# A change to a kernel

A Trainium2 kernel in raw Bass. Each change is traced through the code before it is run; then its result is given, and at the end why.

## The inputs

From the reference program:

~~~python
D_MODEL = 1024
BATCH = 1
SEQ = 512
DEPTH = 1
HEAD_DIM = 64
RWKV_WIDTH = D_MODEL // 2
RWKV_HEADS = RWKV_WIDTH // HEAD_DIM
DECAY_LORA = 64
ICLR_LORA = 64
RWKV_GN_EPS = 64e-5
NSA_WIDTH = D_MODEL // 4
NSA_HEADS = NSA_WIDTH // HEAD_DIM
N_BRANCH = 3
CMP_BLOCK = 32
CMP_STRIDE = 16
SEL_BLOCK = 64
SEL_TOPK = 16
WINDOW = 512
MEM_LEN = 256
MEM_WIDTH = D_MODEL // 4
MEM_HEADS = 4
MEM_HEAD_DIM = MEM_WIDTH // MEM_HEADS
MIX_WIDTH = RWKV_WIDTH + NSA_WIDTH + MEM_WIDTH
ROPE_THETA = 500000.0
ROPE_DIM = HEAD_DIM // 4
Q_BLOCK = 128
NORM_EPS = 1e-6
NEG_INF = -1e30
FORCE_SCORE = 1e4
RWKV_SIZES = (RWKV_WIDTH, RWKV_WIDTH, RWKV_WIDTH, RWKV_WIDTH, DECAY_LORA, ICLR_LORA)
NSA_SIZES = (NSA_WIDTH, NSA_WIDTH, NSA_HEADS * N_BRANCH) + (HEAD_DIM,) * 6
MEM_SIZES = (MEM_WIDTH, MEM_WIDTH)
RWKV_COLS = sum(RWKV_SIZES)
NSA_COLS = sum(NSA_SIZES)
MEM_COLS = sum(MEM_SIZES)
IN_COLS = RWKV_COLS + NSA_COLS + MEM_COLS
DEPTH_2 = 2
N_MIXERS = 2
N_HGRN_LAYERS = DEPTH_2 // 2
def setup_inputs(seed=0):
    out = dict(first_inputs(seed))
    for name, value in second_inputs(seed + 1).items():
        if name != "x":
            out[name + "_2"] = value
    return out
def setup_inputs(seed=0):
    import zlib
    import numpy as np
    out = dict(_drawn_inputs(seed))
    spreads = {}
    factors = {'rwkv_w_up': 8.0,
     'rwkv_k_k': 4.885,
     'rwkv_k_a': 3.099,
     'rwkv_ln_w': 4.143,
     'rwkv_ln_b': 8.0,
     'nsa_gate_b': 6.118,
     'nsa_out_g': 4.246,
     'mem_norm_g': 2.758,
     'mem_out_g': 4.009,
     'att_g_cq_2': 8.0,
     'att_w_iq_2': 3.383,
     'att_g_ik_2': 8.0,
     'att_b_ik_2': 8.0,
     'hgrn_lb_logits_2': 4.644,
     'hgrn_g_norm_2': 8.0}
    for name, (base, spread) in spreads.items():
        noise = np.random.default_rng([zlib.crc32(name.encode()), seed]).standard_normal(out[name].shape)
        drawn = base * np.exp(spread * noise) if base else spread * noise
        out[name] = jnp.asarray(drawn.astype(out[name].dtype))
    for name, factor in factors.items():
        out[name] = (out[name] * factor).astype(out[name].dtype)
    return out
~~~

## The kernel

This version passes the check below. Parts that the changes do not touch are left out, as marked.

~~~python
from contextlib import ExitStack
import numpy as np
import concourse.bass as bass
from concourse import mybir
F32 = mybir.dt.float32
F32R = mybir.dt.float32r
I32 = mybir.dt.int32
ALU = mybir.AluOpType
ACT = mybir.ActivationFunctionType
AX = mybir.AxisListType
P = 128
T = 512
QT = T // P
D = 1024
KT = D // P
HALVES = slice(0, 64), slice(64, P)
M = 256
HD = 64
# ... lines 19 to 22 left out
PR_R, PR_K, PR_V, PR_G, PR_WA = 0, 4, 8, 12, 16
PN_Q, PN_G, PN_C, PN_S, PN_W, PM_Q, PM_G = 17, 19, 21, 22, 23, 24, 26
# ... lines 25 to 32 left out
    at, plan = 0, {}
# ... lines 34 to 39 left out
PLAN, SLABS = stream_plan()
# ... lines 41 to 50 left out
class Ctx:
    def __init__(self, nc, ctx, aps):
        self.nc, self.ctx, self.a = nc, ctx, aps
        self.stage_sems = []
        self.bank = [ctx.enter_context(nc.psum_tensor(f"bank{i}", [P, T], F32)) for i in range(8)]
        self.ring = self.sb("ring", [P, RING, KT, P])
        self.slab_ready = [nc.alloc_semaphore(f"slab_ready{i}") for i in range(RING)]
        self.slab_cast = nc.alloc_semaphore("slab_cast")
        self.slab_split = nc.alloc_semaphore("slab_split")
        self.slab_done = nc.alloc_semaphore("slab_done")
    def sb(self, name, shape, dt=F32):
        return self.ctx.enter_context(self.nc.sbuf_tensor(name, shape, dt))
    def sem(self, name):
        self.stage_sems.append(self.nc.alloc_semaphore(name))
        return self.stage_sems[-1]
# ... lines 66 to 94 left out
    def cast_slab(self, act, n, i=0):
        act.wait_ge(self.slab_ready[n % RING], 16 * (n // RING + 1) + i * 16)
        if n >= self.held:
            act.wait_ge(self.slab_done, n - self.held + 1 + i * RING)
        act.activation(self.parts[:, self.place_of(n), 0, :, :], self.ring[:, n % RING, :, :], ACT.Copy).then_inc(self.slab_cast, 1)
    def split_slab(self, dve, n, i=0):
        dve.wait_ge(self.slab_cast, n + 1 + i * RING)
        dve.tensor_tensor(self.parts[:, self.place_of(n), 1, :, :], self.ring[:, n % RING, :, :],
                          self.parts[:, self.place_of(n), 0, :, :].bitcast(F32), ALU.subtract).then_inc(self.slab_split, 1)
# ... lines 104 to 118 left out
    for _ in range(n):
        pe.matmul(bank[:, 0:2 * P], con(c, "ident"), c.cst[:, 0:2, :], start=True, stop=True)
class TileParts:
    def __init__(self, c, tag, src, hi, lo):
        self.src, self.hi, self.lo = src, hi, lo
        self.cast, self.split = c.sem(f"{tag}_cast"), c.sem(f"{tag}_split")
    def scalar(self, act, k):
        act.activation(self.hi[:, k, :], self.src[:, k, :], ACT.Copy).then_inc(self.cast, 1)
    def vector(self, dve, k):
        dve.wait_ge(self.cast, k + 1)
        dve.tensor_tensor(self.lo[:, k, :], self.src[:, k, :], self.hi[:, k, :].bitcast(F32), ALU.subtract).then_inc(self.split, 1)
# ... lines 130 to 142 left out
def open_dense(c, parts, slab, act=None, dve=None):
# ... lines 144 to 154 left out
class Chain:
    def __init__(self, eng, sem):
        self.eng, self.sem, self.n = eng, sem, 0
    def link(self, ins):
        self.n += 1
        ins.then_inc(self.sem, 1)
        self.eng.wait_ge(self.sem, self.n)
def alloc(c):
# ... lines 163 to 165 left out
    c.cos = c.sb("cos", [P, T])
    c.sin = c.sb("sin", [P, T])
# ... lines 168 to 176 left out
    c.eps = c.sb("eps", [P, 4])
    shapes = dict(h=[P, KT, T], y=[P, KT, T], big=[P, HG_TILES, T], work=[P, 31 * T])
    with ExitStack() as plain:
        c.h, c.y, c.big, c.work = (plain.enter_context(c.nc.sbuf_tensor(n, s, F32)) for n, s in shapes.items())
# ... lines 181 to 183 left out
    c.maskf = c.big[:, 31, :]
    c.reset_in = c.nc.alloc_semaphore("reset_in")
def vec(c, name, m=0):
    j = VECS[name] + m
    return c.vecs[:, j:j + 1]
def con(c, name):
    return c.cst[:, CB[name], :]
def wk(c, at, *shape):
    n = int(np.prod(shape))
    v = c.work[:, at:at + n]
    if len(shape) == 1:
        return v
    names = "abcd"[:len(shape)]
    return v.rearrange(f"p ({' '.join(names)}) -> p {' '.join(names)}", **dict(zip(names[1:], shape[1:])))
# ... lines 198 to 203 left out
CH = 64
# ... lines 205 to 208 left out
def rwkv_rkv(c):
    return wk(c, 16 * T, 4, T)
def stage_in(c):
# ... lines 212 to 220 left out
    loaded, mem_loaded, consts, reset_in = c.sem("in_loaded"), c.sem("in_mem_loaded"), c.sem("in_consts"), c.sem("in_reset")
    squares, stats, roots, inverses = (c.sem(f"in_{n}") for n in ("squares", "stats", "roots", "inverses"))
    memh_ready, h_ready, mem_done, mem_out = (c.sem(f"in_{n}") for n in ("memh_ready", "h_ready", "mem_done", "mem_out"))
    gl_done, gl_out, scaled, omu_ready = (c.sem(f"in_{n}") for n in ("gl_done", "gl_out", "scaled", "omu_ready"))
    free = [c.sem(f"in_free{i}") for i in range(RING)]
    n_mem = PLAN["mem"]
    tables = 5
    ar, bk = rwkv_views(c)
    rkv = iclr = rwkv_rkv(c)
    n, excl, cum = (c.big[:, t:t + 4, :] for t in (17, 21, 25))
    tmp, inv = c.big[:, 29, :], c.big[:, 31, :]
    sig = [wk(c, (20 + m) * T, T) for m in range(3)] + [c.big[:, 30, :]]
    r, k, vv, wa = (c.big[:, t:t + 4, :] for t in (PR_R, PR_K, PR_V, PR_WA))
    sq_out, sums_made, root_out, inv_out, spread, n_out = (c.sem(f"rp_{x}") for x in
# ... lines 235 to 242 left out
    with nc.Block() as block:
# ... lines 244 to 337 left out
        def _(pe):
# ... lines 339 to 354 left out
            def key_spread(m):
# ... lines 356 to 359 left out
                pe.matmul(spread_banks[m % 2][:, :], con(c, "pick")[at, :], inv[at, :], start=True, stop=True,
                          tile_position=(32 * m, 0)).then_inc(spread, 1)
# ... lines 362 to 368 left out
            def bonus(m):
# ... lines 370 to 372 left out
                pe.matmul(rk_banks[m % 2][:, :], con(c, "blk"), iclr[:, m, :], start=True, stop=True).then_inc(rk_made, 1)
# ... lines 374 to 434 left out
        def _(dve):
            ch = Chain(dve, chain_s)
            dve.wait_ge(loaded, 16 * tables)
# ... lines 438 to 443 left out
            dve.wait_ge(norm.spread, 1)
# ... lines 445 to 448 left out
            def shift(i):
# ... lines 450 to 452 left out
                dve.wait_ge(scaled, i + 1)
                dve.scalar_tensor_tensor(c.big[:, t, 1:T], c.bank[i % RING][:, 0:T - 1], vec(c, "mu", t), c.big[:, t, 1:T],
                                         ALU.mult, ALU.add).then_inc(free[i % RING], 1)
            def key(m):
                dve.wait_ge(spread, m + 1)
# ... lines 458 to 475 left out
            def bonus_out(m):
                dve.wait_ge(rk_made, m + 1)
                dve.tensor_tensor(rkv[:, m, :], rk_banks[m % 2][:, :], vv[:, m, :], ALU.mult).then_inc(y_out, 1)
            for i in range(RW_HEAD):
                shift(i)
                if i == 2:
                    dve.wait_ge(roots, 1)
                    dve.reciprocal(root_m, root_m).then_inc(inverses, 1)
# ... lines 484 to 491 left out
                if i == 6:
                    dve.wait_ge(root_out, 1)
                    ch.link(dve.tensor_scalar(inv, inv, 1e-12, None, ALU.max))
                    dve.reciprocal(inv, inv).then_inc(inv_out, 1)
# ... lines 496 to 520 left out
def rwkv_levels():
    order = [(("ga", 0), ("gb", 0), ("ma", 0), ("mb", 0), ("vt", 0), ("bt", 0), ("et", 1), ("uy", 2)),
             (("p1", 0), ("x", 1), ("p1t", 0), ("xt", 1), ("sa", 2)),
             (("p2", 0), ("x2t", 1), ("p2t", 0), ("r2", 0), ("y", 2), ("st", 2)),
             (("p3t", 0), ("v1", 1), ("r3", 0), ("yt", 2)),
# ... lines 526 to 528 left out
        for names in order:
            levels.append([(n, s - lag) for n, lag in names if 0 <= s - lag < NCH and (n, s - lag) != ("st", NCH - 1)])
    return levels
DENSE_BANK = 5
# ... lines 533 to 538 stand in the diff
    flat = lambda x: x.rearrange("p a b -> p (a b)")
    gm = [flat(c.h[:, 2 * i:2 * i + 2, :]).rearrange("p (h t) -> p h t", h=8) for i in range(3)]
    w = c.h[:, 6, :]
    sv = [wk(c, 10240 + T * i, T) for i in range(3)]
    bt = [wk(c, 11776 + T * i, T) for i in range(3)]
    names = ("du", "dl", "ou", "r", "pa", "pat", "pb", "pbt", "et")
    buf = dict(zip(names, [c.big[:, i, :] for i in (*range(8), 28)]))
    u, ysb, st = (wk(c, 14336 + T * i, T) for i in range(3))
    yt = c.y[:, 0:4, :]
# ... lines 548 to 555 left out
    out_at, turn, before, held = {}, {}, {}, {}
    counts = {"dve": 0, "act": 0}
    for key in steps:
# ... lines 559 to 565 left out
        else:
            b = sum(1 for k2 in turn if k2[0] not in ("uy", "y")) % DENSE_BANK
            turn[key] = b
            before[key] = held.get(b)
# ... lines 570 to 576 stand in the diff
        e, n = out_at[key]
        eng.wait_ge(dve_out if e == "dve" else act_out, n)
    def need_made(eng, key):
        eng.wait_ge(made, made_at[key])
    def rows(ch):
        return HALVES[ch % 2]
    def heads(x, ch, h):
        return x[rows(ch), h * HD:(h + 1) * HD]
    def h8(x, ch):
        return x[rows(ch), :].rearrange("p (h t) -> p h t", h=8)
    def halves(key):
        return [bank(key)[HD * i:HD * i + HD, 0:4 * HD].rearrange("p (h t) -> p h t", h=4) for i in range(2)]
    def by_parity(x, at):
        v = x[at, :].rearrange("p (h t) -> p h t", h=8)
        return v[:, 0:8:2, :], v[:, 1:8:2, :]
# ... lines 592 to 598 stand in the diff
                for key in keys:
                    if before.get(key):
                        need(pe, *before[key])
            def each(*products):
# ... lines 603 to 634 left out
            def turned(ch):
                room(("vt", ch))
                for m in range(4):
                    at = (PR_V + m) * T + (ch - 1) * CH
                    src = c.big[:, :, :].rearrange("p a b -> p (a b)")[:, at:at + P]
# ... lines 640 to 794 left out
        def _(pool):
            mask = lambda n, at: con(c, n)[at, at].unsqueeze(1).to_broadcast([HD, 8, HD])
            b = buf
            for s in range(NCH + 2):
                if s < NCH:
# ... lines 800 to 808 left out
                    pool.tensor_tensor(h8(b["ou"], s), q, mask("omask_u", HALVES[0]), ALU.mult).then_inc(pool_in, 1)
                    pool.wait_ge(pool_in, 3 * s + 1)
                    pool.tensor_tensor(h8(b["r"], s), h8(b["du"], s), mask("ident", rows(s)), ALU.add).then_inc(pool_in, 1)
# ... lines 812 to 817 left out
                        ins = pool.tensor_scalar(pcb[:, m * P:(m + 1) * P], con(c, "blk"), c.pc[:, m, s - 2:s - 1], None, ALU.mult)
                    ins.then_inc(pool_p, 1)
        @block.vector
        def _(dve):
# ... lines 822 to 831 left out
            for key in steps:
# ... lines 833 to 836 left out
                if name in ("ga", "gb"):
                    odd = name == "gb"
                    ins = dve.tensor_tensor(gm[ch % 3][:, odd:8:2, :], bank(key)[:, :].rearrange("p (h t) -> p h t", h=4),
                                            con(c, "gmask").unsqueeze(1).to_broadcast([P, 4, P]), ALU.mult)
                elif name in ("ma", "mb"):
                    odd = name == "mb"
# ... lines 843 to 859 left out
                elif name == "st":
# ... lines 861 to 863 left out
                    else:
                        need(dve, "st", ch - 1)
                        dve.tensor_tensor(st, bank(key)[:, :], st, ALU.add).then_inc(half, 1)
                        dve.wait_ge(half, ch)
# ... lines 868 to 871 left out
class Unit:
    def __init__(self, q, k, keys, mask, vals, keep=None):
        self.q, self.k, self.keys, self.mask, self.vals, self.keep = q, k, keys, mask, vals, keep
        self.parts = [(j * P, min(P, keys - j * P)) for j in range((keys + P - 1) // P)]
class Attend:
    SCORES, OUT = (0, 1, 2), (6, 7)
    WEIGHTS, TURNS = 5, 4
    TURN, SUM = 3, 4
    def __init__(self, c, tag, units, at, group, finishes, fill=None, turned=(3, 4, 5), aside=None, scale=HD ** -0.5):
        self.c, self.units, self.group, self.finishes, self.scale = c, units, group, finishes, scale
        self.fill, self.banks, self.aside = fill or {}, turned, aside
        sem = lambda n: c.sem(f"{tag}_{n}")
        self.scored, self.maxed, self.exped, self.kept = sem("scored"), sem("maxed"), sem("exped"), sem("kept")
        self.turned, self.copied = sem("turned"), sem("copied")
        self.summed, self.finished, self.chain = sem("summed"), sem("finished"), sem("chain")
        self.e = [wk(c, at + i * T, T) for i in range(self.WEIGHTS)]
        self.t = [wk(c, at + (self.WEIGHTS + i) * T, T) for i in range(self.TURNS)]
        n = len(units)
        self.low, self.den, self.inv = (wk(c, at + 9 * T, 3, 128)[:, i, 0:n] for i in range(3))
        self.kept_to = [sum(1 for u in units[:i + 1] if u.keep is not None) for i in range(n)]
        self.link = None
# ... lines 893 to 899 left out
    def tensor_turn(self, pe, n):
        c, units = self.c, self.units
# ... lines 902 to 931 left out
    def scalar_turn(self, act, n):
        units = self.units
# ... lines 934 to 947 left out
    def vector_turn(self, dve, n):
        units = self.units
        if self.link is None:
            self.link = Chain(dve, self.chain)
        ch = self.link
# ... lines 953 to 959 left out
        if 0 <= n - 1 < len(units) and units[n - 1].keep is not None:
            e = self.weights(n - 1)
            dve.wait_ge(self.exped, n)
            dve.tensor_tensor_reduce(e, e, units[n - 1].keep, 1.0, 0.0, ALU.mult, ALU.add, self.den[:, n - 1:n]).then_inc(self.kept, 1)
        if 0 <= n - self.SUM < len(units) and (n - self.SUM + 1) % self.group == 0:
            i, g = n - self.SUM, (n - self.SUM) // self.group
            self.wait_weights(dve, i)
            den, inv = (x[:, i + 1 - self.group:i + 1] for x in (self.den, self.inv))
            if units[i].keep is not None:
                ch.link(dve.tensor_scalar(den, den, 1e-30, None, ALU.max))
            ch.link(dve.reciprocal(inv, den))
            dve.wait_ge(self.summed, i + 1)
            pv = self.c.bank[self.OUT[g % 2]][:, 0:self.group * HD].rearrange("p (h d) -> p h d", d=HD)
            self.finishes[g](dve, ch, pv, inv).then_inc(self.finished, 1)
    def turns(self):
        return range(len(self.units) + self.SUM)
NC = (T - 32) // 16 + 1
def nsa_padded(c):
# ... lines 978 to 1113 stand in the diff
    y_out = c.sem("na_y_out")
    tmp = wk(c, 15616, 4, HD)
    units, finishes = [], []
    def spread(x):
        return x.unsqueeze(2).to_broadcast([P, 4, HD])
    def gated(q, b):
        def finish(dve, ch, pv, inv):
            g, dst = coef[:, (q * 3 + b) * 4:(q * 3 + b) * 4 + 4], out[:, q, 0:4, :]
            ch.link(dve.tensor_tensor(g, inv, c.gate[:, q, :].rearrange("p (h b) -> p h b", b=3)[:, :, b], ALU.mult))
            if b == 0:
                return dve.tensor_tensor(dst, pv, spread(g), ALU.mult)
# ... lines 1125 to 1127 left out
    def plain(q):
        def finish(dve, ch, pv, inv):
            return dve.tensor_tensor(out[:, q, 4:8, :], pv, spread(inv), ALU.mult)
        return finish
    for q in range(QT):
        cols, keys = slice(q * P, (q + 1) * P), (q + 1) * P
        causal = c.maskf[:, (QT - 1 - q) * P:T]
        sel, win = ((x[:, 0:keys], odd[:, i, 0:keys]) for i, x in enumerate((ks, kw)))
        units += [Unit(c.big[:, PN_Q + h // 2, cols], kc[:, h % 2, :], NC, cmask[:, 0, q, :], [vc[0:NC, :]], keep=cmask[:, 1, q, :])
                  for h in range(4)]
        units += [Unit(qr[:, h // 2, cols], sel[h % 2], keys, causal, [vs[:, j, :] for j in range(q + 1)]) for h in range(4)]
        units += [Unit(c.big[:, PM_Q + h // 2, cols], km[:, h % 2, h // 2, :], M, c.maskf[:, 0:M],
# ... lines 1140 to 1148 stand in the diff
        def _(sp):
            c.load_slabs(sp, PLAN["out"] + RING, PLAN["out"] + MIX_TILES)
        @block.tensor
        def _(pe):
            for n in at.turns():
                at.tensor_turn(pe, n)
            for q in range(QT):
                pe.wait_ge(o_sem, 4 + q)
                for m in range(4):
                    mm = pe.transpose(c.bank[q][:, m * P:(m + 1) * P],
                                      out[:, q, 2 * m:2 * m + 2, :].rearrange("p h d -> p (h d)"), con(c, "ident"))
# ... lines 1160 to 1176 stand in the diff
            dve.tensor_tensor(flat(sq), out, out, ALU.mult).then_inc(o_sem, 1)
            dve.wait_ge(o_sem, 1)
            dve.tensor_reduce(ssq, sq.rearrange("p q (h d) -> p (q h) d", d=HD), AX.X, ALU.add).then_inc(o_sem, 1)
            dve.wait_ge(root, 1)
            dve.reciprocal(ssq, ssq).then_inc(o_sem, 1)
            dve.wait_ge(o_sem, 3)
            for q in range(QT):
                dve.tensor_tensor(out[:, q, :, :], out[:, q, :, :], ssq[:, 8 * q:8 * q + 8].unsqueeze(2).to_broadcast([P, 8, HD]),
                                  ALU.mult).then_inc(o_sem, 1)
            for q in range(QT):
                dve.wait_ge(turned, q + 1)
                for m in range(4):
                    g = vec(c, "nsa_g", m) if m < 2 else vec(c, "mem_g", m - 2)
# ... lines 1190 to 1200 stand in the diff
    def turn_of(self, n):
        m, x = divmod(n - self.FIRST, self.EVERY)
        return (m, x) if 0 <= m < MIX_TILES and x < self.SPAN else None
    def tensor(self, pe, n):
        if self.turn_of(n) is None:
            return
        c = self.c
        m, x = self.turn_of(n)
        slab, last = self.slab + m // 2, 3 * self.HALF - 1
        if x == 0 and m % 2 == 0:
            c.slab_wait(pe, slab)
            if m:
# ... lines 1213 to 1218 stand in the diff
                self.y.wait(pe, k)
            w, y = c.slab_parts(slab, m % 2 * self.HALF + k), self.y.tile(k)
            mm = pe.matmul(c.bank[self.BANK][:, :], w[part // 2], y[part % 2], start=d == 0, stop=d == last, skip_group_check=True)
# ... lines 1222 to 1246 stand in the diff
            dve.tensor_tensor(c.x[:, m, :], c.x[:, m, :], c.bank[self.BANK][:, :], ALU.add)\
               .then_inc(c.slab_done if m % 2 else self.added, 1)
ALPHA = 4 ** 0.25
def wait_tile(eng, added, m):
# ... lines 1251 to 1254 left out
class Norm:
    def __init__(self, c, tag, squares, at, kind, g, b=None, eps=1):
        self.squares = squares
        self.c, self.kind, self.g, self.b, self.eps = c, kind, g, b, eps
        sem = lambda n: c.sem(f"{tag}_{n}")
        self.sq_out, self.sums, self.root, self.small = sem("sq_out"), sem("sums"), sem("root"), sem("small")
        self.spread, self.chain = sem("spread"), sem("norm_chain")
        self.x_added, self.sq_added = sem("x_added"), sem("sq_added")
        self.acc = wk(c, at * T, 2, T)
        self.st = wk(c, 0, 8, QT)
    def scalar_square(self, act, added, m):
        wait_tile(act, added, m)
        act.activation(self.squares[:, m, :], self.c.x[:, m, :], ACT.Square).then_inc(self.sq_out, 1)
    def pool(self, pool):
        for m in range(1, KT - 1):
            pool.wait_ge(self.sq_out, m + 1)
# ... lines 1271 to 1281 left out
    def tensor(self, pe, added):
# ... lines 1283 to 1299 left out
        pe.wait_ge(self.sq_out, KT)
        sums(c.bank[1], self.squares[:, KT - 1, :], False).then_inc(self.sums, 1)
        warm(c, pe, c.bank[4], 4)
        pe.wait_ge(self.small, 1)
        for j, row in enumerate((4, 5)[:2 if self.kind == "ln" else 1]):
# ... lines 1305 to 1307 left out
            mm.then_inc(self.spread, 1)
    def scalar(self, act, ahead=None):
        c, st = self.c, self.st
        act.wait_ge(self.root, 1)
        act.activation(st[:, 3, :], st[:, 2, :], ACT.Sqrt, bias=c.eps[:, self.eps:self.eps + 1]).then_inc(self.root, 1)
        if ahead:
            for n in range(PARTS):
                c.cast_slab(act, ahead + n)
    def vector(self, dve, ahead=None):
        c, st = self.c, self.st
        ch = Chain(dve, self.chain)
        dve.wait_ge(self.sums, 1)
        if self.kind == "ln":
            ch.link(dve.tensor_scalar(st[:, 0, :], c.bank[0][:, 0:QT], 1.0 / D, None, ALU.mult))
            ch.link(dve.tensor_tensor(st[:, 1, :], st[:, 0, :], st[:, 0, :], ALU.mult))
            dve.wait_ge(self.sums, 2)
            dve.scalar_tensor_tensor(st[:, 2, :], c.bank[1][:, 0:QT], 1.0 / D, st[:, 1, :], ALU.mult, ALU.subtract)\
               .then_inc(self.root, 1)
        else:
            dve.tensor_scalar(st[:, 2, :], c.bank[1][:, 0:QT], 1.0 / D, None, ALU.mult).then_inc(self.root, 1)
        dve.wait_ge(self.root, 2)
        ins = dve.reciprocal(st[:, 4, :], st[:, 3, :])
        if self.kind == "ln":
            ch.link(ins)
            ins = dve.scalar_tensor_tensor(st[:, 5, :], st[:, 0, :], -1.0, st[:, 4, :], ALU.mult, ALU.mult)
        ins.then_inc(self.small, 1)
        if ahead:
            for n in range(PARTS):
                c.split_slab(dve, ahead + n)
class Apply:
    def __init__(self, c, tag, parts=True):
        self.c, self.n, self.parts = c, c.norm, parts
        self.scaled, self.normed, self.final, self.split = (c.sem(f"{tag}_{n}") for n in ("scaled", "normed", "final", "split"))
        self.cast = c.sem(f"{tag}_x_cast")
    def vector(self, dve):
        c, n = self.c, self.n
        if n.kind == "rms":
            for k in range(KT):
                dve.scalar_tensor_tensor(c.x[:, k, :], c.x[:, k, :], vec(c, n.g[0], n.g[1] + k), c.bank[2][:, :],
                                         ALU.mult, ALU.mult).then_inc(self.normed, 1)
            return
        for k in range(KT + 1):
            if k < KT:
                dve.tensor_tensor(c.x[:, k, :], c.x[:, k, :], c.bank[2][:, :], ALU.mult).then_inc(self.scaled, 1)
            if k >= 1:
                dve.wait_ge(self.scaled, k)
                dve.tensor_tensor(c.x[:, k - 1, :], c.x[:, k - 1, :], c.bank[3][:, :], ALU.add).then_inc(self.normed, 1)
    def scalar(self, act):
        c, n = self.c, self.n
        for k in range(KT):
            act.wait_ge(self.normed, k + 1)
            if n.kind == "rms":
                act.activation(c.hr[:, k, :], c.x[:, k, :], ACT.Copy).then_inc(self.final, 1)
                continue
            affine = dict(bias=vec(c, n.b[0], n.b[1] + k), scale=vec(c, n.g[0], n.g[1] + k))
            if self.parts:
                act.activation(c.hr[:, k, :], c.x[:, k, :], ACT.Identity, **affine).then_inc(self.cast, 1)
                act.wait_ge(self.cast, k + 1)
            act.activation(c.x[:, k, :], c.x[:, k, :], ACT.Identity, **affine).then_inc(self.final, 1)
# ... lines 1367 to 1375 left out
    def wait_banks(self, pe):
        pe.wait_ge(self.normed, KT)
# ... lines 1378 to 1381 left out
def stage_project(c, tag, slab, alpha, norm, next_parts, src=None):
# ... lines 1383 to 1429 left out
def stage_out(c):
    tag, half = "out", KT // 2
    slab, slabs = PLAN["out"] + half, MIX_TILES // 2
# ... lines 1433 to 1489 left out
def stage_ffn(c, layer):
# ... lines 1491 to 1497 left out
    silu, prod = wk(c, T, 2, T), wk(c, 3 * T, 2, T)
# ... lines 1499 to 1609 left out
IH = 8
# ... lines 1611 to 1623 left out
def stage_dsa_in(c):
# ... lines 1625 to 1627 left out
    sem = lambda n: c.sem(f"di_{n}")
    loaded, tab, sins, free, chain, chain_a = sem("loaded"), sem("tab"), sem("sins"), sem("free"), sem("chain"), sem("chain_a")
    raw_out, sq_made, sq_out, root_out, normed, kin = (sem(n) for n in ("raw_out", "sq_made", "sq_out", "root_out", "normed", "kin"))
    q_made, q_out, rot_made, cosd, roped, dup, misc, wi_made = (sem(n) for n in
# ... lines 1632 to 1639 left out
    sq = wk(c, 16 * T, 3, T)
    wwi = wk(c, 19 * T, KT, IH)
    tables = ((c.cos[:, :], c.sin[:, :], "inv_q"), (cosi, sini, "inv_i"))
# ... lines 1643 to 1646 left out
    with nc.Block() as block:
# ... lines 1648 to 1762 left out
        def _(pool):
# ... lines 1764 to 1775 left out
            for n in range(UQ_TILES):
                pool.wait_ge(q_out, n + 1)
                dst = v["q"][:, n, :] if n < 8 else v["qi"][:, n - 8, :]
                pool.tensor_tensor(dst, raw[:, n % 4, :], c.cos[:, :] if n < 8 else cosi, ALU.mult).then_inc(cosd, 1)
        @block.vector
        def _(dve):
# ... lines 1782 to 1823 left out
            for n in range(UQ_TILES):
                dst = v["q"][:, n, :] if n < 8 else v["qi"][:, n - 8, :]
# ... lines 1826 to 1832 left out
def stage_dsa(c):
    nc = c.nc
    v = dsa_views(c)
    sem = lambda n: c.sem(f"ix_{n}")
    made, relu_out, taken, chain = sem("made"), sem("relu_out"), sem("taken"), sem("chain")
# ... lines 1838 to 1841 left out
    items = [(q, h) for q in late for h in range(IH)]
    out = c.h[:, :, :].rearrange("p a b -> p (a b)").rearrange("p (q h d) -> p q h d", q=QT, d=HD)
    turned = c.sem("da_o_turned")
    units, finishes = [], []
# ... lines 1846 to 1856 left out
    fill = {n: 1 if n > 16 else 2 for n in range(4, len(units))} | {3: 10, 16: 6}
    at = Attend(c, "da", units, 8 * T, 8, finishes, fill)
    with nc.Block() as block:
# ... lines 1860 to 1886 left out
        def _(dve):
# ... lines 1888 to 1902 left out
            def pick(n):
# ... lines 1904 to 1919 left out
SUB = 16
# ... lines 1921 to 1925 left out
def stage_hgrn(c):
    nc = c.nc
    n0 = PLAN["hg"]
    sem = lambda n: c.sem(f"hg_{n}")
    chain, fg_out, ln_out, k_out, diff_out, exp_out, clear, lb_s = (sem(n) for n in
        ("chain", "fg_out", "ln_out", "k_out", "diff_out", "exp_out", "clear", "lb"))
    qe_out, qc_out, ke_out, ki_out, at_out, state_out, y_out, sq_out = (sem(n) for n in
        ("qe_out", "qc_out", "ke_out", "ki_out", "at_out", "state_out", "y_out", "sq_out"))
    vt_made, kt_made, a_made, u_made, o_made, sum_made, spread, v_out, kt_out, root, small, tile_out = (sem(n) for n in
        ("vt_made", "kt_made", "a_made", "u_made", "o_made", "sum_made", "spread", "v_out", "kt_out", "root", "small", "tile_out"))
    two = lambda at: [wk(c, at + T * i, T) for i in range(2)]
    b, eb, qe, ke, qc, vt, kt, at, sq = (two(2 * T * i) for i in range(9))
# ... lines 1938 to 2298 left out
    inv = np.float32(500000.0) ** (-np.arange(half, dtype=np.float32) / np.float32(half))
    ang = positions[None, :].astype(np.float32) * inv[:, None]
    cos = np.ones((P, len(positions)), np.float32)
    sin = np.zeros((P, len(positions)), np.float32)
# ... lines 2303 to 2328 left out
    cosn, sinn = _rope(8, np.arange(T))
# ... lines 2330 to 2338 left out
        "cpos": np.tile(i["nsa_cmp_pos"][0].T, (2, 1)),
        "cw1": np.concatenate([i[n][0].reshape(32, HD, HD).transpose(1, 0, 2) for n in ("nsa_cmp_k_w1", "nsa_cmp_v_w1")]),
        "cw2k": np.tile(i["nsa_cmp_k_w2"][0], (1, 2)), "cw2v": i["nsa_cmp_v_w2"][0],
# ... lines 2342 to 2353 left out
def kernel(**inputs):
# ... lines 2355 to 2358 left out
    for name, a in pack({n: np.asarray(v) for n, v in inputs.items()}).items():
        arrays[f"in_{name}"] = np.ascontiguousarray(a)
        aps[name] = nc.dram_tensor(f"in_{name}", a.shape, mybir.dt.from_np(a.dtype), kind="ExternalInput").ap()
# ... lines 2362 to 2365 left out
~~~

## The check

Each version is built for the chip and then run in the instruction-level simulator with its race detector on. The run must end, and the outputs must be finite and agree with the reference within bounds. A version can fail by a data race, a semaphore race, a deadlock, NaN or inf, wrong values, a read of memory that it has not written, or a refusal by the build. The simulator fills memory that was never written with NaN and refuses most reads of bytes that still belong to an earlier tile.

## Change 1, to the kernel above

~~~diff
--- before.py
+++ after.py
@@ -533,6 +533,13 @@
 PAIRS = KT // 2
 def first_level(j):
     return 9 * j // 2
+def nsa_tables(c):
+    small = c.big[:, 30, :]
+    v = dict(cosn=c.cos[:, :], sinn=c.big[:, 29, :], maskf=c.maskf, cpos=small[:, 256:288], cw2k=small[0:HD, 288:416],
+             cw2v=small[0:HD, 416:480])
+    v["cw1"] = c.y[:, 4:8, :].rearrange("p a b -> p (a b)").rearrange("p (l d) -> p l d", l=32)
+    v["cmask"] = small[:, 0:2 * QT * NC].rearrange("p (a q j) -> p a q j", a=2, q=QT)
+    return v
 def stage_rwkv_chunks(c):
     nc = c.nc
     ar, bk = rwkv_views(c)
@@ -570,7 +577,7 @@
             held[b] = key
     made, dve_out, act_out, pool_in, pool_p = (c.sem(f"rc_{n}") for n in
                                                ("products_made", "vector_out", "scalar_out", "pool_split", "pool_decay"))
-    started, half = c.sem("rc_started"), c.sem("rc_state_half")
+    tables, half = c.sem("rc_tables"), c.sem("rc_state_half")
     def bank(key):
         return c.bank[turn[key]]
     def need(eng, *key):
@@ -592,7 +599,10 @@
     with nc.Block() as block:
         @block.sync
         def _(sp):
+            for name, dst in nsa_tables(c).items():
+                sp.dma_start(dst, c.a[name]).then_inc(tables, 16)
             c.load_slabs(sp, n_ns + RING, PLAN["out"] + RING)
+            sp.wait_ge(tables, 16 * len(nsa_tables(c)))
         @block.tensor
         def _(pe):
             def room(*keys):
@@ -978,136 +988,105 @@
     return wk(c, 14592, 2, 2, M), wk(c, 13568, 2, T)
 def stage_middle(c):
     nc, a = c.nc, c.a
-    yt, rkv = c.y[:, 0:4, :], rwkv_rkv(c)
-    mean_made, centred, sq_out, var_made, root_out, scaled, affine, silu, ch_s = (c.sem(f"ro_{n}") for n in
-        ("mean_made", "centred", "sq_out", "var_made", "root_out", "scaled", "affine", "silu", "chain"))
+    rkv = rwkv_rkv(c)
+    tab = nsa_tables(c)
+    cos, sin, pos, w1, w2k, w2v = (tab[n] for n in ("cosn", "sinn", "cpos", "cw1", "cw2k", "cw2v"))
     qr, ks, kw = wk(c, 0, 2, T), wk(c, 1024, T), wk(c, 1536, T)
     vs, vw = wk(c, 2048, QT, HD), wk(c, 2304, QT, HD)
-    w1, ub, pos = wk(c, 2560, 32, HD), wk(c, 4608, 32, NC), wk(c, 5632, 32)
-    w2k, w2v, hc = wk(c, 5664, P), wk(c, 5792, HD), wk(c, 12000, 2, NC)
+    ub, hc = wk(c, 4608, 32, NC), wk(c, 12000, 2, NC)
     kc, vc = wk(c, 5856, 2, NC), wk(c, 5952, HD)
     km, odd = nsa_padded(c)
     padded, x_loaded = c.sem("np_padded"), c.sem("np_x_loaded")
-    loaded, rot, cosd, sind, roped, dup, vt_made = (c.sem(f"np_{n}") for n in
-        ("loaded", "rot", "cosd", "sind", "roped", "dup", "vt_made"))
+    rot, cosd, sind, roped, dup, vt_made, vt_out = (c.sem(f"np_{n}") for n in
+        ("rot", "cosd", "sind", "roped", "dup", "vt_made", "vt_out"))
     ub_out, h_made, h_out, kv_made = (c.sem(f"np_{n}") for n in ("ub_out", "h_made", "h_out", "kv_made"))
-    pairs = [(c.big[:, PN_Q, :], qr[:, 0, :], P), (c.big[:, PN_Q + 1, :], qr[:, 1, :], P),
-             (c.big[0:HD, PN_S, :], ks[0:HD, :], HD), (c.big[0:HD, PN_W, :], kw[0:HD, :], HD)]
+    pairs = [(c.big[0:HD, PN_S, :], ks[0:HD, :], HD), (c.big[0:HD, PN_W, :], kw[0:HD, :], HD),
+             (c.big[:, PN_Q, :], qr[:, 0, :], P), (c.big[:, PN_Q + 1, :], qr[:, 1, :], P)]
     with nc.Block() as block:
         @block.sync
         def _(sp):
-            for dst, src in ((c.cos[:, :], a["cosn"]), (c.sin[:, :], a["sinn"]), (c.maskf[:, :], a["maskf"]),
-                             (pos, a["cpos"]), (w1, a["cw1"]), (w2k[0:HD, :], a["cw2k"]), (w2v[0:HD, :], a["cw2v"]),
-                             (wk(c, 6016, 2, QT, NC), a["cmask"])):
-                sp.dma_start(dst, src).then_inc(loaded, 16)
             for i in range(KT // 2):
                 sp.dma_start(c.x[:, 2 * i:2 * i + 2, :], a["xt"][:, 2 * i:2 * i + 2, :]).then_inc(x_loaded, 16)
             for i, x in enumerate((ks, kw)):
-                sp.wait_ge(roped, 3 + i)
+                sp.wait_ge(roped, 1 + i)
                 sp.dma_start(odd[HD:P, i, :], x[0:HD, :]).then_inc(dup, 16)
             sp.wait_ge(dup, 32)
             sp.wait_ge(x_loaded, 16 * (KT // 2))
         @block.tensor
         def _(pe):
-            for m in range(4):
-                pe.matmul(c.bank[m][:, :], con(c, "blk"), yt[:, m, :], start=True, stop=True).then_inc(mean_made, 1)
             for i, (src, _, n) in enumerate(pairs):
                 pe.matmul(c.bank[4 + i][0:n, :], con(c, "rot_q")[0:n, 0:n], src, start=True, stop=True).then_inc(rot, 1)
-            for m in range(4):
-                pe.wait_ge(sq_out, m + 1)
-                pe.matmul(c.bank[m][:, :], con(c, "blk"), c.h[:, m, :], start=True, stop=True).then_inc(var_made, 1)
             for i, t in enumerate((PN_S, PN_W)):
-                pe.wait_ge(sind, i + 1)
                 for q in range(QT):
-                    mm = pe.transpose(c.bank[4 + i][:, q * P:(q + 1) * P], c.big[:, t, q * P:(q + 1) * P], con(c, "ident"))
+                    mm = pe.transpose(c.bank[2 + i][:, q * P:(q + 1) * P], c.big[:, t, q * P:(q + 1) * P], con(c, "ident"))
                 mm.then_inc(vt_made, 1)
             pe.wait_ge(ub_out, 1)
-            pe.wait_ge(sind, 4)
-            for i in range(2):
-                rows = slice(HD * i, HD * i + HD)
-                for l in range(32):
-                    mm = pe.matmul(c.bank[6 + i][0:HD, 0:NC], w1[rows, l, :], ub[rows, l, :], start=l == 0, stop=l == 31)
-                mm.then_inc(h_made, 1)
+            for l in range(32):
+                for i, rows in enumerate(HALVES):
+                    mm = pe.matmul(c.bank[i][0:HD, 0:NC], w1[rows, l, :], ub[rows, l, :], start=l == 0, stop=l == 31)
+                    if l == 31:
+                        mm.then_inc(h_made, 1)
             pe.wait_ge(h_out, 2)
-            pe.matmul(c.bank[6][:, 64:64 + NC], w2k[0:HD, :], hc[0:HD, 0, :], start=True, stop=True).then_inc(kv_made, 1)
-            pe.matmul(c.bank[7][0:NC, 64:128], hc[0:HD, 1, :], w2v[0:HD, :], start=True, stop=True).then_inc(kv_made, 1)
+            pe.matmul(c.bank[0][:, 64:64 + NC], w2k, hc[0:HD, 0, :], start=True, stop=True).then_inc(kv_made, 1)
+            pe.matmul(c.bank[1][0:NC, 64:128], hc[0:HD, 1, :], w2v, start=True, stop=True).then_inc(kv_made, 1)
         @block.scalar
         def _(act):
-            for g in (*range(PR_G, PR_G + 4), PN_G, PN_G + 1, PM_G, PM_G + 1):
-                act.activation(c.big[:, g, :], c.big[:, g, :], ACT.Silu).then_inc(silu, 1)
             for m in range(4):
-                act.wait_ge(centred, m + 1)
-                act.activation(c.h[:, m, :], yt[:, m, :], ACT.Square).then_inc(sq_out, 1)
-            for m in range(4):
-                act.wait_ge(var_made, m + 1)
-                act.activation(c.h[:, 4 + m, :], c.bank[m][:, :], ACT.Sqrt, bias=c.eps[:, 2:3], scale=1.0 / HD).then_inc(root_out, 1)
-            for i, (t, v) in enumerate(((PN_S, vs), (PN_W, vw))):
+                act.activation(rkv[:, m, :], rkv[:, m, :], ACT.Identity, bias=vec(c, "ln_b", m))
+            for i, v in enumerate((vs, vw)):
                 act.wait_ge(vt_made, i + 1)
-                act.activation(v, c.bank[4 + i][:, :].rearrange("p (q d) -> p q d", q=QT)[:, :, HD:P], ACT.Copy)
-            for m in range(4):
-                act.wait_ge(scaled, m + 1)
-                act.activation(yt[:, m, :], yt[:, m, :], ACT.Identity, bias=vec(c, "ln_b", m), scale=vec(c, "ln_w", m))\
-                   .then_inc(affine, 1)
+                act.activation(v, c.bank[2 + i][:, :].rearrange("p (q d) -> p q d", q=QT)[:, :, HD:P], ACT.Copy)
+            for g in (PR_G, PR_G + 1):
+                act.activation(c.big[:, g, :], c.big[:, g, :], ACT.Silu)
             for i in range(2):
                 act.wait_ge(h_made, i + 1)
-                act.activation(hc[0:HD, i, :], c.bank[6 + i][0:HD, 0:NC], ACT.Silu).then_inc(h_out, 1)
+                act.activation(hc[0:HD, i, :], c.bank[i][0:HD, 0:NC], ACT.Silu).then_inc(h_out, 1)
+            for g in (PR_G + 2, PR_G + 3):
+                act.activation(c.big[:, g, :], c.big[:, g, :], ACT.Silu)
             act.wait_ge(kv_made, 1)
             act.wait_ge(padded, 1)
             for i, half in enumerate(HALVES):
-                act.activation(kc[half, i, :], c.bank[6][half, 64:64 + NC], ACT.Copy)
+                act.activation(kc[half, i, :], c.bank[0][half, 64:64 + NC], ACT.Copy)
             act.wait_ge(kv_made, 2)
-            act.activation(vc[0:NC, :], c.bank[7][0:NC, 64:128], ACT.Copy)
+            act.activation(vc[0:NC, :], c.bank[1][0:NC, 64:128], ACT.Copy)
+            for g in (PN_G, PN_G + 1, PM_G, PM_G + 1):
+                act.activation(c.big[:, g, :], c.big[:, g, :], ACT.Silu)
         @block.gpsimd
         def _(pool):
             ch = Chain(pool, padded)
             ch.link(pool.memset(kc, 0.0))
+            ch.link(pool.memset(odd[0:HD, :, :], 0.0))
             for x in (ks, kw):
                 ch.link(pool.memset(x[HD:P, :], 0.0))
-            ch.link(pool.memset(odd[0:HD, :, :], 0.0))
             for i, half in enumerate(HALVES):
                 ch.link(pool.memset(km[HALVES[1 - i], i, :, :], 0.0))
                 ch.link(pool.tensor_copy(km[half, i, :, :], c.km[half, :, :]))
-            pool.wait_ge(loaded, 16 * 8)
-            for i, (src, dst, n) in enumerate(pairs):
-                pool.tensor_tensor(dst, src, c.cos[0:n, :], ALU.mult).then_inc(cosd, 1)
+        def rope_sum(dve, i):
+            _, dst, n = pairs[i]
+            dve.wait_ge(sind, i + 1)
+            dve.wait_ge(cosd, i + 1)
+            dve.tensor_tensor(dst, dst, c.big[0:n, i, :], ALU.add).then_inc(roped, 1)
         @block.vector
         def _(dve):
-            ch = Chain(dve, ch_s)
-            for m in range(4):
-                dve.wait_ge(mean_made, m + 1)
-                dve.scalar_tensor_tensor(yt[:, m, :], c.bank[m][:, :], -1.0 / HD, yt[:, m, :], ALU.mult, ALU.add)\
-                   .then_inc(centred, 1)
-            dve.wait_ge(loaded, 16 * 8)
             src = c.big[:, PN_C, :]
             for l0 in (0, 16):
                 ins = dve.tensor_tensor(ub[:, l0:l0 + 16, :], src[:, l0:l0 + 16 * NC].rearrange("p (j l) -> p l j", l=16),
                                         pos[:, l0:l0 + 16].unsqueeze(2).to_broadcast([P, 16, NC]), ALU.add)
             ins.then_inc(ub_out, 1)
-            for i, (_, dst, n) in enumerate(pairs):
-                b = c.big[0:n, i, :]
+            for i, (src, dst, n) in enumerate(pairs):
+                dve.tensor_tensor(dst, src, cos[0:n, :], ALU.mult).then_inc(cosd, 1)
                 dve.wait_ge(rot, i + 1)
-                dve.tensor_tensor(b, c.bank[4 + i][0:n, :], c.sin[0:n, :], ALU.mult).then_inc(sind, 1)
-            for i, (_, dst, n) in enumerate(pairs):
-                dve.wait_ge(sind, i + 1)
-                dve.wait_ge(cosd, i + 1)
-                dve.tensor_tensor(dst, dst, c.big[0:n, i, :], ALU.add).then_inc(roped, 1)
-            for m in range(4):
-                dve.wait_ge(root_out, m + 1)
-                dve.wait_ge(sq_out, m + 1)
-                ch.link(dve.reciprocal(c.h[:, 4 + m, :], c.h[:, 4 + m, :]))
-                dve.tensor_tensor(yt[:, m, :], yt[:, m, :], c.h[:, 4 + m, :], ALU.mult).then_inc(scaled, 1)
-            dve.wait_ge(silu, 4)
-            for m in range(4):
-                dve.wait_ge(affine, m + 1)
-                ch.link(dve.tensor_tensor(c.y[:, m, :], yt[:, m, :], rkv[:, m, :], ALU.add))
-                dve.tensor_tensor(c.y[:, m, :], c.y[:, m, :], c.big[:, PR_G + m, :], ALU.mult)
+                dve.tensor_tensor(c.big[0:n, i, :], c.bank[4 + i][0:n, :], sin[0:n, :], ALU.mult).then_inc(sind, 1)
+                if i:
+                    rope_sum(dve, i - 1)
+            rope_sum(dve, 3)
 def stage_nsa(c):
     nc, a = c.nc, c.a
     qr, ks, kw = wk(c, 0, 2, T), wk(c, 1024, T), wk(c, 1536, T)
     vs, vw = wk(c, 2048, QT, HD), wk(c, 2304, QT, HD)
     kc, vc = wk(c, 5856, 2, NC), wk(c, 5952, HD)
     km, odd = nsa_padded(c)
-    cmask = wk(c, 6016, 2, QT, NC)
+    cmask = nsa_tables(c)["cmask"]
     out = wk(c, 6272, QT, 8, HD)
     coef, ssq, o_sem, sq_sem, root, turned = wk(c, 8320, P), wk(c, 8448, QT * 8), *(c.sem(f"na_{n}") for n in
                                                                                      ("o", "sq", "root", "o_turned"))
@@ -1140,9 +1119,13 @@
                        [c.vm[:, j, h * HD:(h + 1) * HD] for j in range(2)]) for h in range(4)]
         units += [Unit(qr[:, h // 2, cols], win[h % 2], keys, causal, [vw[:, j, :] for j in range(q + 1)]) for h in range(4)]
         finishes += [gated(q, 0), gated(q, 1), plain(q), gated(q, 2)]
-    head = OutHead(c)
-    fill = {n: 12 if n == 0 else 1 for n in range(len(units)) if n == 0 or head.turn_of(n + Attend.TURN) is None}
-    at = Attend(c, "na", units, 8576, 4, finishes, fill, (3, 4), head.tensor)
+    groups = GroupNorm(c)
+    head = OutHead(c, groups)
+    def aside(pe, n):
+        groups.tensor(pe, n)
+        head.tensor(pe, n)
+    fill = {n: 6 if n == 0 else 1 for n in range(len(units)) if n + Attend.TURN not in (8, 9, 10, 11) and head.turn_of(n + Attend.TURN) is None}
+    at = Attend(c, "na", units, 8576, 4, finishes, fill, (3, 4), aside)
     sq = wk(c, 8576, QT, 8 * HD)
     with nc.Block() as block:
         @block.sync
@@ -1160,17 +1143,17 @@
                 mm.then_inc(turned, 1)
         @block.scalar
         def _(act):
-            head.scalar(act, None)
             for n in at.turns():
                 at.scalar_turn(act, n)
+                groups.scalar(act, n)
                 head.scalar(act, n)
             act.wait_ge(o_sem, 2)
             act.activation(ssq, ssq, ACT.Sqrt, bias=c.eps[:, 0:1], scale=1.0 / HD).then_inc(root, 1)
         @block.vector
         def _(dve):
-            head.vector(dve, None)
             for n in at.turns():
                 at.vector_turn(dve, n)
+                groups.vector(dve, n)
                 head.vector(dve, n)
             dve.wait_ge(at.finished, len(finishes))
             flat = lambda x: x.rearrange("p q (h d) -> p q h d", d=HD)
@@ -1190,11 +1173,70 @@
                     gate = (PN_G if m < 2 else PM_G - 2) + m
                     dve.scalar_tensor_tensor(c.y[:, 4 + m, q * P:(q + 1) * P], c.bank[q][:, m * P:(m + 1) * P], g,
                                              c.big[:, gate, q * P:(q + 1) * P], ALU.mult, ALU.mult)
+class GroupNorm:
+    BANK, SPREAD = 5, 8
+    def __init__(self, c):
+        self.c = c
+        self.y, self.rkv = c.y[:, 0:4, :], rwkv_rkv(c)
+        self.sq, self.inv = c.h[:, 4:8, :], c.big[:, 8, :]
+        sem = lambda n: c.sem(f"gn_{n}")
+        self.mean_made, self.centred, self.sq_out, self.var_made = sem("mean_made"), sem("centred"), sem("sq_out"), sem("var_made")
+        self.root_out, self.inv_out, self.spread, self.normed = sem("root_out"), sem("inv_out"), sem("spread"), sem("normed")
+        self.done, self.chain = sem("done"), sem("chain")
+        self.link = None
+    def tensor(self, pe, n):
+        c, b = self.c, self.c.bank[self.BANK]
+        if n < 4:
+            if n:
+                pe.wait_ge(self.centred, n)
+            pe.matmul(b[:, :], con(c, "blk"), self.y[:, n, :], start=True, stop=True).then_inc(self.mean_made, 1)
+        elif n == 5:
+            pe.wait_ge(self.centred, 4)
+            for m in range(4):
+                pe.wait_ge(self.sq_out, m + 1)
+                mm = pe.matmul(b[32 * m:32 * m + 32, :], con(c, "blk")[:, 0:P:4], self.sq[:, m, :], start=True, stop=True)
+            mm.then_inc(self.var_made, 1)
+        elif 0 <= n - self.SPREAD < 4:
+            m = n - self.SPREAD
+            pe.wait_ge(self.inv_out, 2)
+            if m:
+                pe.wait_ge(self.normed, m)
+            rows = slice(32 * m, 32 * m + 32)
+            pe.matmul(b[:, :], con(c, "pick")[rows, :], self.inv[rows, :], start=True, stop=True,
+                      tile_position=(32 * m, 0)).then_inc(self.spread, 1)
+    def scalar(self, act, n):
+        c = self.c
+        if 1 <= n <= 4:
+            act.wait_ge(self.centred, n)
+            act.activation(self.sq[:, n - 1, :], self.y[:, n - 1, :], ACT.Square).then_inc(self.sq_out, 1)
+        elif n == 6:
+            act.wait_ge(self.var_made, 1)
+            act.activation(self.inv, c.bank[self.BANK][:, :], ACT.Sqrt, bias=c.eps[:, 2:3], scale=1.0 / HD).then_inc(self.root_out, 1)
+    def vector(self, dve, n):
+        c, b = self.c, self.c.bank[self.BANK]
+        if self.link is None:
+            self.link = Chain(dve, self.chain)
+        ch = self.link
+        if n < 4:
+            dve.wait_ge(self.mean_made, n + 1)
+            dve.scalar_tensor_tensor(self.y[:, n, :], b[:, :], -1.0 / HD, self.y[:, n, :], ALU.mult, ALU.add).then_inc(self.centred, 1)
+        elif n in (6, 7):
+            dve.wait_ge(self.root_out, 1)
+            half = self.inv[:, M * (n - 6):M * (n - 5)]
+            dve.reciprocal(half, half).then_inc(self.inv_out, 1)
+        elif 0 <= n - self.SPREAD < 4:
+            m = n - self.SPREAD
+            y = self.y[:, m, :]
+            dve.wait_ge(self.spread, m + 1)
+            dve.tensor_tensor(y, y, b[:, :], ALU.mult).then_inc(self.normed, 1)
+            dve.wait_ge(self.normed, m + 1)
+            ch.link(dve.scalar_tensor_tensor(y, y, vec(c, "ln_w", m), self.rkv[:, m, :], ALU.mult, ALU.add))
+            dve.tensor_tensor(y, y, c.big[:, PR_G + m, :], ALU.mult).then_inc(self.done, 1)
 class OutHead:
-    FIRST, EVERY, SPAN, HALF = 2, 8, 6, KT // 2
+    FIRST, EVERY, SPAN, HALF = 12, 7, 6, KT // 2
     BANK = 5
-    def __init__(self, c):
-        self.c, self.slab = c, PLAN["out"]
+    def __init__(self, c, groups):
+        self.c, self.slab, self.groups = c, PLAN["out"], groups
         c.place_parts(0, c.bigr)
         self.y = TileParts(c, "oh_y", c.y, c.hr, c.yr)
         self.made, self.added = c.sem("oh_made"), c.sem("oh_added")
@@ -1213,6 +1255,8 @@
                 c.slab_done_wait(pe, slab - 1)
         elif x == 0:
             pe.wait_ge(self.added, m // 2 + 1)
+        if x == 0 and m == 0:
+            pe.wait_ge(self.groups.normed, 4)
         for d in (2 * x, 2 * x + 1):
             k, part = divmod(d, 3)
             if m == 0 and part == 0:
@@ -1222,25 +1266,17 @@
         if d == last:
             mm.then_inc(self.made, 1)
     def scalar(self, act, n):
-        if n is None:
-            self.c.cast_slab(act, self.slab)
-            for k in range(2):
-                self.y.scalar(act, k)
-        elif n in (0, 1):
-            self.y.scalar(act, n + 2)
-        elif n in (4, 20, 36):
-            self.c.cast_slab(act, self.slab + 1 + n // 16)
+        if 9 <= n < 13:
+            act.wait_ge(self.groups.done, n - 8)
+            self.y.scalar(act, n - 9)
+        if n in (8, 14, 27, 41):
+            self.c.cast_slab(act, self.slab + (8, 14, 27, 41).index(n))
     def vector(self, dve, n):
         c = self.c
-        if n is None:
-            c.split_slab(dve, self.slab)
-            for k in range(2):
-                self.y.vector(dve, k)
-            return
-        if n in (0, 1):
-            self.y.vector(dve, n + 2)
-        elif n in (5, 21, 37):
-            c.split_slab(dve, self.slab + 1 + n // 16)
+        if 10 <= n < 14:
+            self.y.vector(dve, n - 10)
+        if n in (9, 15, 28, 42):
+            c.split_slab(dve, self.slab + (9, 15, 28, 42).index(n))
         m, x = divmod(n - self.FIRST - self.SPAN, self.EVERY)
         if 0 <= m < MIX_TILES and x == 0:
             dve.wait_ge(self.made, m + 1)
~~~

### Trace

1. What the diff alters, in order.
 - `nsa_tables` is new: views of `c.big` tiles 29, 30 and 31, `c.y[:, 4:8]` and `c.cos`.
 - `stage_rwkv_chunks`: sync now loads these tables; the semaphore `started` becomes `tables`.
 - `stage_middle`: group norm removed, `rkv` gets `ln_b` in place, rope pairs reordered, `vt` moved to banks 2 and 3, the compression MLP moved to banks 0 and 1.
 - `stage_nsa`: `cmask` comes from the tables; `GroupNorm` and `OutHead` run inside the Attend turns.
 - `GroupNorm` is new: bank 5, `c.y[:, 0:4]`, `rwkv_rkv(c)`, `c.h[:, 4:8]`, `c.big[:, 8]`.
 - `OutHead`: FIRST 12, EVERY 7, and new cast and split turns.

2. Do the table views fit and stay clear? NC = (512 − 32)//16 + 1 = 31. `cmask` takes 2·4·31 = 248 columns of tile 30, `cpos` 256:288, `cw2k` 288:416 and `cw2v` 416:480, all disjoint. `cw1` is 32·64 = 2048 floats, exactly four tiles of `c.y`. The chunk stage's `buf` takes `c.big` tiles 0 to 7 and 28, `yt` takes `c.y[:, 0:4]`, and the projections end at tile 27. No printed chunk-stage write meets tiles 29 to 31. Eight DMAs, then `sp.wait_ge(tables, 16 * len(nsa_tables(c)))` = 128. All eight land inside that block.

3. Which waits left `stage_middle` with the removed blocks? `loaded` went, replaced by `tables` one stage earlier. PE's `sind` waits before `vt` went too, but `vt` now writes banks 2 and 3, while rope reads banks 4 to 7 and the MLP has 0 and 1. No bank is shared there. The MLP chains alternate banks 0 and 1, so the second chain's start flag leaves the first chain's bits alone: the Trainium skill limits its clearing to the output's own 2 KiB bank and written quadrants. The `kv` products wait `h_out` 2, hence both Silu reads are over.

4. Rope order: for pair i the vector engine writes `dst` (`cosd` i+1) and `c.big[0:n, i]` (`sind` i+1), and `rope_sum` waits on both. Trips: i=0 has no sum, i=1 sums 0, i=3 sums 2, then `rope_sum(dve, 3)`. `ks` and `kw` are now pairs 0 and 1, and sync waits `roped` 1 and 2, which matches. Pool clears only `x[HD:P]` of them, while rope writes `0:HD`. Nothing overlaps.

5. Can the GroupNorm handshakes deadlock? PE turn 0 raises `mean_made` 1; the vector engine at turn 0 raises `centred` 1; PE turn 1 waits for it. ACT turns 1 to 4 raise `sq_out` 1 to 4, and PE turn 5 waits for 4. ACT turn 6 waits `var_made`, vector turns 6 and 7 wait `root_out` and raise `inv_out` to 2, and PE turn 8 waits for 2. PE turn 9 waits `normed` 1 from vector turn 8. Each group-norm wait points to the same turn or an earlier one. Lines 902 to 931, which call `aside`, are left out; no claim is made on them.

6. Is bank 5 handed over safely? Mean writes after turn 0 follow `centred`, the variance write waits `centred` 4, the spread writes wait `inv_out` 2 (after the Sqrt read) and then `normed` m. Head turn 12 waits `groups.normed` 4, which follows the last read by `tensor_tensor(y, y, b...)`. Each handover has a semaphore. The variance outputs start at partitions 0, 32, 64 and 96, legal column tiles.

7. Head schedule: 4·16 = 64 units give turns 0 to 67. Tile m=7 runs at turns 61 to 66, and its add at 12+6+49 = 67 is the last turn. Casts at 8, 14, 27, 41: m=1 is added at turn 25, before cast 27, and m=3 at 39, before cast 41. `y.scalar` at 9 to 12 waits `done` 1 to 4 from vector turns 8 to 11. The schedule closes. The number of parts tiles held is set in omitted lines.

8. Where does `rkv` live while GroupNorm reads it? `rwkv_rkv` returns `wk(c, 16 * T, 4, T)`: floats 8192 to 10240 of `c.work`. Formerly `stage_middle` consumed it with `ch.link(dve.tensor_tensor(c.y[:, m, :], yt[:, m, :], rkv[:, m, :], ALU.add))`, before `stage_nsa` began. Now its only consumer is GroupNorm at vector turns 8 to 11, inside `stage_nsa`.

9. Does `stage_nsa` put something else there? `at = Attend(c, "na", units, 8576, ...)` and `self.e = [wk(c, at + i * T, T) for i in range(self.WEIGHTS)]`. So e[0] is 8576..9088, e[1] 9088..9600, e[2] 9600..10112, e[3] 10112..10624. `out` is 6272..8320, `coef` 8320..8448, `ssq` 8448..8480. These cover most of `rkv`. Tiles: rkv[0] 8192..8704, rkv[1] 8704..9216, rkv[2] 9216..9728, rkv[3] 9728..10240.

10. Are those bytes written before turns 8 to 11? With five weight buffers taken in turn, unit 0 (31 keys) fills 8576..8607 inside rkv[0], and unit 5 (128 keys) fills 8576..8704 there. Unit 1 fills 9088..9119 inside rkv[1]; unit 6 fills 9088..9216 in rkv[1]. Unit 2 fills 9600..9631 in rkv[2], and unit 7 fills 9600..9728. The keep multiply for unit 0 runs in place on `e` at vector turn 1. At turn 7 the first finish puts gate coefficients into 8320..8324, also rkv[0]. All of this precedes the read at turn 8.

11. Does any other copy save it? GroupNorm has `self.y, self.rkv = c.y[:, 0:4, :], rwkv_rkv(c)`, and no hunk moves `rwkv_rkv` or Attend's 8576. `stage_middle` only biases `rkv` in place. The reads therefore find softmax weights in place of the bonus plus `ln_b`.

12. Would this show as a race first? The weights of units 0 to 7 likely precede these reads by turns. Later exps follow the vector engine's maxima. A race report is possible but not shown. The stale bytes are finite softmax weights, so neither NaN nor an unwritten read arises. About 128 token columns in each of several tiles are wrong, then gated and projected into the output.

13. Weighing: semaphores, banks and table loads close on the printed lines. The overlap of `rkv` (8192..10240) with Attend's weights (from 8576) is certain on every schedule and spoils the normalised RWKV branch. The forecast is a run that ends with finite but wrong outputs; a race over the shared bytes is the lesser possibility.

Verdict before the run: it gives wrong values (chance of passing: 4 in 100).

### Result

The version produced NaN or inf.

~~~text
NonfiniteError: dt.float32@x_set:[[4096, 128], [1, 512]]_acted has 512 nonfinite elements, 0.78125%
~~~

## Trying a fix

Steps 9 to 11 found it, with `coef` in step 10. The 512 values are likely 128 features times the 4 columns 8320..8324: rows without compressed keys give `inv` near 1e30, and squaring overflows. The repair gives the bonus `w1`'s old floats, 2560..4608, unused on the printed lines.

~~~diff
--- before.py
+++ after.py
@@ -534,4 +534,6 @@
 def first_level(j):
     return 9 * j // 2
+def rwkv_bonus(c):
+    return wk(c, 2560, 4, T)
 def nsa_tables(c):
     small = c.big[:, 30, :]
@@ -990,4 +992,5 @@
     nc, a = c.nc, c.a
     rkv = rwkv_rkv(c)
+    biased = rwkv_bonus(c)
     tab = nsa_tables(c)
     cos, sin, pos, w1, w2k, w2v = (tab[n] for n in ("cosn", "sinn", "cpos", "cw1", "cw2k", "cw2v"))
@@ -1033,5 +1036,5 @@
         def _(act):
             for m in range(4):
-                act.activation(rkv[:, m, :], rkv[:, m, :], ACT.Identity, bias=vec(c, "ln_b", m))
+                act.activation(biased[:, m, :], rkv[:, m, :], ACT.Identity, bias=vec(c, "ln_b", m))
             for i, v in enumerate((vs, vw)):
                 act.wait_ge(vt_made, i + 1)
@@ -1178,5 +1181,5 @@
     def __init__(self, c):
         self.c = c
-        self.y, self.rkv = c.y[:, 0:4, :], rwkv_rkv(c)
+        self.y, self.rkv = c.y[:, 0:4, :], rwkv_bonus(c)
         self.sq, self.inv = c.h[:, 4:8, :], c.big[:, 8, :]
         sem = lambda n: c.sem(f"gn_{n}")
~~~

The biased bonus now lies between `vw`, which ends at 2560, and `ub`, which starts at 4608, and all Attend buffers start at 8576. Its four tiles fill the 2048 floats exactly, so no printed writer touches it before turns 8 to 11. The old `w1` load already wrote there in this stage. What remains is a second fault hidden so far, such as the bank of the filler matmuls or the number of slabs held, both left out. Chance of passing: 83 in 100.

The patched version passed the check.

The pass confirms that with the biased bonus at 2560..4608 the nonfinite values are gone and the outputs agree; the patched version was not run on a chip. The patch cures the overlap by moving the bytes, adds no wait and keeps GroupNorm inside the Attend turns. It costs 2048 floats of `c.work` per partition until vector turn 11 of `stage_nsa`. The words "unused on the printed lines" and "all Attend buffers start at 8576" hold only for the stages up to that read: `stage_dsa` later places its Attend at `8 * T`, which is 4096, and `stage_hgrn` lays its pairs of buffers over 2560..4608. The patch takes the bonus away from `coef` and from the weights at once, so the pass does not show which of these writes or which instruction raised the message, and the empty mask rows rest on values not printed.

## Why change 1 failed

The rule is buffer lifetime: bytes must keep the value meant for a read from the write that made it until that read, through every stage in between. `rkv` kept its place in `c.work` while its read moved into `stage_nsa`, where `coef` is `wk(c, 8320, P)`. The passing kernel consumed `rkv` in `stage_middle`, before these writes. A chip would be harmed too: the overwrite of `rkv[0]` by `coef` is ordered before the read (not run).

The trace in hindsight. Steps 8 to 11 reached the overlap. Step 12 went wrong: "The stale bytes are finite softmax weights, so neither NaN nor an unwritten read arises." It weighed only the weights, although step 10 had just placed gate coefficients in `rkv[0]`. Their size was not computed. `ch.link(dve.tensor_scalar(den, den, 1e-30, None, ALU.max))` followed by `reciprocal` gives 1e30 for an empty row, and a square, likely `ACT.Square` in `scalar_square`, overflows on anything above about 1.8e19.

Step 13 carries the error into its forecast of "finite but wrong outputs". The overlap that it names, with Attend's weights from 8576, is real, but it leaves out `coef` (8320..8448), which step 9 had listed. Step 10 also leaves out unit 3 (likely `e[3]`, from 10112), which touches `rkv[3]`. Its "All of this precedes the read at turn 8" is not shown by the printed lines for units 6 and 7; the tiles they touch, `rkv[1]` and `rkv[2]`, are read only at turns 9 and 10. The race mentioned in step 12 is not what the message reports.

To carry over. When a read moves later, list every write to the same bytes between its old place and its new one, and carry the largest value each can leave there through the later operations before calling the result finite.
